# A change to a kernel

A Trainium2 kernel in raw Bass. Each change is traced through the code before it is run; then its result is given, and at the end why.

## The inputs

From the reference program:

~~~python
D_MODEL = 1024
BATCH = 1
SEQ = 256
DEPTH = 4
N_MIXERS = 3
MEM_LEN = 256
BLOCK = 128
ROPE_THETA = 10000.0
NEG = -1e30
LN_EPS = 1e-5
RMS_EPS = 1e-6
A_HEADS = 16
A_KV_HEADS = 4
A_HEAD_DIM = 64
A_WINDOW = 128
LRU_WIDTH = D_MODEL
LRU_BLOCKS = 4
LRU_BLOCK_W = LRU_WIDTH // LRU_BLOCKS
LRU_CONV = 4
LRU_C = 8.0
C_HEADS = 8
C_NOPE = 128
C_ROPE = 64
C_V = 128
C_Q_RANK = 384
C_KV_RANK = 256
X_HEADS = 4
X_HEAD_DIM = D_MODEL // X_HEADS
D_FF = 2816
FFN_CONV = 3
ALPHA = (2.0 * DEPTH) ** 0.25
BETA = (8.0 * DEPTH) ** -0.25
N_A = (DEPTH + 2) // 3
N_B = (DEPTH + 1) // 3
N_C = DEPTH // 3
DEPTH_2 = 2
HEAD_DIM = 64
N_HEADS_TOTAL = D_MODEL // HEAD_DIM
N_MEM_HEADS = 4
N_MIX_HEADS = N_HEADS_TOTAL - N_MEM_HEADS
D_MIX = N_MIX_HEADS * HEAD_DIM
D_MEMQ = N_MEM_HEADS * HEAD_DIM
MEM_TOKENS = 256
CONV_WIDTH = 3
Q_BLOCK = 128
DILATED_BRANCHES = ((128, 1), (512, 4), (2048, 16))
N_MIXERS_2 = 2
N_A_LAYERS = (DEPTH_2 + 1) // 2
N_B_LAYERS = DEPTH_2 // 2
NORM_EPS = 1e-6
def setup_inputs(seed=0):
    out = dict(first_inputs(seed))
    for name, value in second_inputs(seed + 1).items():
        if name != "x":
            out[name + "_2"] = value
    return out
def setup_inputs(seed=0):
    import zlib
    import numpy as np
    out = dict(_drawn_inputs(seed))
    spreads = {}
    factors = {'a_sinks': 4.158,
     'b_conv_b': 6.776,
     'b_b_rgate': 8.0,
     'b_b_igate': 8.0,
     'c_q_norm': 8.0,
     'c_kv_norm': 8.0,
     'f_conv_b': 8.0,
     'norm_mem_2': 4.576,
     'conv_b_2': 2.719}
    for name, (base, spread) in spreads.items():
        noise = np.random.default_rng([zlib.crc32(name.encode()), seed]).standard_normal(out[name].shape)
        drawn = base * np.exp(spread * noise) if base else spread * noise
        out[name] = __import__('jax').numpy.asarray(drawn.astype(out[name].dtype))
    for name, factor in factors.items():
        out[name] = (out[name] * factor).astype(out[name].dtype)
    return out
~~~

## The kernel

This version passes the check below. Parts that the changes do not touch are left out, as marked.

~~~python
from contextlib import ExitStack, contextmanager
import concourse.bass as bass
from concourse import mybir
F32 = mybir.dt.float32
F32R = mybir.dt.float32r
ACT = mybir.ActivationFunctionType
ALU = mybir.AluOpType
AX = mybir.AxisListType.X
P = 128
SEQ = 256
TB = SEQ // P
D = 1024
KT = D // P
DEPTH = 4
DEPTH_2 = 2
ALPHA = (2.0 * DEPTH) ** 0.25
LN_EPS = 1e-5
RMS_EPS = 1e-6
FF = 2816
FT = FF // P
TAPS = 3
A_HEADS, A_KV, HD = 16, 4, 64
C_HEADS, C_NOPE, C_ROPE, C_V, C_QR, C_KVR = 8, 128, 64, 128, 384, 256
X_HEADS, X_HD = 4, 256
LRU_TAPS, LRU_C = 4, 8.0
MIX_HEADS, MEM_HEADS = 12, 4
D_MIX, D_MEMQ = MIX_HEADS * HD, MEM_HEADS * HD
UNIT = 1024
RING = 6
AHEAD = 4
BANK = 512
class Count:
    def __init__(self, prog, name, by=1):
        self.prog, self.by, self.n = prog, by, 0
        self.sem = prog.ctx.enter_context(prog.nc.semaphore(name))
    def up(self, ins):
        ins.then_inc(self.sem, self.by)
        self.n += 1
        return self.now()
    def now(self):
        return (self, self.n, self.prog.loop is not None)
    def at(self, n):
        return (self, n, self.prog.loop is not None)
class Lane:
    def __init__(self, prog, eng, name):
        self.prog, self.eng = prog, eng
        self.done = Count(prog, name)
        self.seen = {}
    def wait(self, *marks):
        for m in marks:
            if isinstance(m, list):
                self.wait(*m)
                continue
            count, n, inside = m
            if n <= 0 and not inside:
                continue
            key = (count, inside)
            if self.seen.get(key, -1) >= n:
                continue
            self.seen[key] = n
            if inside:
                i, per = self.prog.loop
                self.eng.wait_ge(count.sem, i * (per[count] * count.by) + n * count.by)
            else:
                self.eng.wait_ge(count.sem, n * count.by)
    def __call__(self, after, issue):
        self.wait(*after)
        return self.done.up(issue(self.eng))
class Program:
    def __init__(self, nc, ctx):
        self.nc, self.ctx, self.loop = nc, ctx, None
        self.pe = Lane(self, nc.tensor, "pe_done")
        self.act = Lane(self, nc.scalar, "act_done")
        self.dve = Lane(self, nc.vector, "dve_done")
        self.pool = Lane(self, nc.gpsimd, "pool_done")
        self.sp = Lane(self, nc.sync, "sp_done")
        self.lanes = [self.pe, self.act, self.dve, self.pool, self.sp]
    @contextmanager
    def repeat(self, times, per):
        start = {c: c.n for c in per}
        for lane in self.lanes:
            lane.seen = {k: v for k, v in lane.seen.items() if not k[1]}
        with self.nc.Fori(0, times) as i:
            self.loop = (i, per)
            yield i
        self.loop = None
        for c, n in per.items():
            assert c.n - start[c] == n, (c.sem, c.n - start[c], n)
            c.n = start[c] + n * times
        for lane in self.lanes:
            lane.seen = {k: v for k, v in lane.seen.items() if not k[1]}
    def sbuf(self, name, shape, dt=F32):
        return self.ctx.enter_context(self.nc.sbuf_tensor(name, shape, dt))
class Split:
    def __init__(self, prog, name, tiles):
        self.hi = prog.sbuf(name + "_hi", [P, tiles, SEQ], F32R)
        self.lo = prog.sbuf(name + "_lo", [P, tiles, SEQ], F32R)
        self.ready, self.busy = [[]] * tiles, []
class WeightStream:
    def __init__(self, prog, total):
        self.prog, self.total = prog, total
        self.raw = prog.sbuf("w_raw", [P, RING, UNIT])
        self.hi = prog.sbuf("w_hi", [P, RING, UNIT], F32R)
        self.lo = prog.sbuf("w_lo", [P, RING, UNIT], F32R)
        self.landed = [Count(prog, f"w_landed{s}", 16) for s in range(RING)]
        self.hi_done = Count(prog, "w_hi_done")
        self.lo_done = Count(prog, "w_lo_done")
        self.used = Count(prog, "w_used")
        self.next = 0
        self.split_next = 0
        self.hold = None
    def counts(self, units):
        per = {c: units // RING for c in self.landed}
        per.update({self.hi_done: units, self.lo_done: units, self.used: units})
        return per
    def skip(self, units):
        self.next += units
        self.split_next += units
    def split(self):
        v, p = self.split_next, self.prog
        self.split_next += 1
        if v >= self.total and p.loop is None:
            return
        s = v % RING
        p.act.wait(self.landed[s].at(v // RING + 1), self.used.at(v - RING + 1))
        self.hi_done.up(p.nc.scalar.copy(self.hi[:, s, :], self.raw[:, s, :]))
        p.dve.wait(self.hi_done.at(v + 1))
        self.lo_done.up(p.nc.vector.tensor_tensor(
            self.lo[:, s, :], self.raw[:, s, :], self.hi[:, s, :].bitcast(F32), ALU.subtract))
    def catch_up(self):
        last = self.next - 1 + AHEAD
        if self.hold is not None:
            last = min(last, self.hold + RING - 1)
        while self.split_next <= last:
            self.split()
    def take(self, src):
        u, p = self.next, self.prog
        self.next += 1
        s, (_, k, n) = u % RING, src.shape
        p.sp.wait(self.lo_done.at(u - RING + 1))
        self.landed[s].up(p.nc.sync.dma_start(
            self.raw[:, s, 0:k * n].rearrange("p (k n) -> p k n", k=k), src))
        self.catch_up()
        p.pe.wait(self.lo_done.at(u + 1))
        return [t[:, s, 0:k * n].rearrange("p (k n) -> p k n", k=k) for t in (self.hi, self.lo)]
def product(nc, out, stat, mov, first, last):
    nc.tensor.matmul(out, stat[0], mov[0], start=first, stop=False)
    nc.tensor.matmul(out, stat[0], mov[1], start=False, stop=False)
    return nc.tensor.matmul(out, stat[1], mov[0], start=False, stop=last)
def rows(ap, n=P):
    return ap.rearrange("(k p) n -> p k n", p=n)
class Model:
    def __init__(self, nc, ctx, t, total):
# ... lines 154 to 162 left out
        self.psum = ctx.enter_context(nc.psum_tensor("psum", [P, 8, BANK], F32))
# ... lines 164 to 168 left out
        self.xt = Split(p, "xt", KT)
# ... lines 170 to 193 left out
        self.stat = p.sbuf("stat", [P, 2, 4, 4])
# ... lines 195 to 204 left out
    def load(self, dst, src, after=(), count=None):
        if count is None:
            count = self.loads[self.load_turn % len(self.loads)]
            self.load_turn += 1
            self.pool.wait(count.now())
        self.pool.wait(*after)
        with self.nc.allow_non_contiguous_dma(reason="small parameter"):
            ins = self.nc.gpsimd.dma_start(dst, src)
        return count.up(ins)
    def bank(self, wide=False):
        k = self.turn % 8 if wide else 4 + self.turn % 4
        self.turn += 1
        self.pe.wait(*self.bank_free[k])
        return k
# ... lines 219 to 240 left out
        at = 0
# ... lines 242 to 251 left out
    def turn_params(self):
        for src, r, at in self.par_jobs:
            k = self.bank()
            m = self.pe([self.par_loaded, self.consts],
                        lambda e: e.transpose(self.psum[:, k, 0:r], src, self.ident[0:r, 0:r]))
            m = self.act([m], lambda e: e.copy(self.par[:, at:at + r], self.psum[:, k, 0:r]))
            self.bank_free[k] = [m]
        self.par_ready = m
        self.dve.wait(m)
    def cols(self, name, off, n):
        a = self.col[name] + off
        return self.par[:, a:a + n]
    def split_out(self, dst, tiles, src, after=(), scale=None):
        hi, lo = dst.hi[:, tiles, :], dst.lo[:, tiles, :]
        m = self.act([*after, *dst.busy], lambda e: e.copy(hi, src))
        m2 = self.dve([m], lambda e: e.tensor_tensor(lo, src, hi.bitcast(F32), ALU.subtract))
        for j in range(tiles.start, tiles.stop):
            dst.ready[j] = [m2]
        return m2
    def to_features(self, src, ntiles, dst, tile0, after, gain=None, bias=None):
        banks, marks = {}, {}
# ... lines 273 to 310 left out
    def split_scaled(self, dst, f, tiles, nt, m):
        self.fresh_busy[f] = [self.split_out(dst, tiles, self.fresh[:, f, 0:nt, :], [m])]
    def rsqrt(self, src, col, eps, after):
        r = self.norm[:, col:col + 2]
        m = self.dve(after, lambda e: e.tensor_scalar(r, src, eps, None, ALU.add))
        return self.pool([m, self.half_neg], lambda e: e.tensor_tensor(r, r, self.eps_pow[:], ALU.pow))
    def feature_out(self, out, unit, x, x0=0):
        hi, lo = unit
        n = hi.shape[1]
        for k in range(n):
            self.pe.wait(x.ready[x0 + k])
            ins = product(self.nc, out, (hi[:, k, :], lo[:, k, :]),
                          (x.hi[:, x0 + k, :], x.lo[:, x0 + k, :]), k == 0, k == n - 1)
        return ins
    def token_out(self, outs, units, x, ktiles):
        k0 = 0
        for src in units:
# ... lines 328 to 337 left out
        x.busy = [m]
# ... lines 339 to 373 left out
        x.busy = [m]
        return m1
    def project_tokens(self, w, col0, n, x):
        kn = 2 if n > 256 else 4 if n > P else KT
        ks = [self.bank() for _ in range(TB)]
        outs = [self.psum[:, k, 0:n] for k in ks]
        units = [rows(w)[:, j:j + kn, col0:col0 + n] for j in range(0, KT, kn)]
        m = self.token_out(outs, units, x, KT)
        return ks, outs, m
# ... lines 383 to 389 left out
        self.w.hold = self.w.next
        for b in range(TB):
            part_done(b, 0, m)
        units = [self.w.take(src) for src in half(1)]
# ... lines 394 to 404 left out
        self.w.hold = None
        x.busy = [m]
# ... lines 407 to 416 left out
        done = self.dve([m], lambda e: e.tensor_tensor(dst, dst, swap, ALU.add))
        self.swap_busy = [done]
        return m, done
    def turn_half(self, half, ntiles, dst, done):
        m = self.turn_tokens(lambda b, i: self.tok[:, b, half * BANK + i * P:half * BANK + (i + 1) * P],
                             ntiles, dst, [done])
        self.tok_half_busy[half] = self.tok_busy
        return m
    def rotated(self, w, col, n, half, dst, waiting):
        ks, outs, m = self.project_tokens(w, col, n, self.xt)
        for b in range(TB):
            read, done = self.rope(outs[b], n // HD, b, self.tok[:, b, half * BANK:half * BANK + n].rearrange(
                "p (h d) -> p h d", d=HD), [m, *self.tok_half_busy[half]])
            self.bank_free[ks[b]] = [read]
        if waiting is not None:
            self.turn_half(*waiting)
        return (half, n // P, dst, done)
    def turn_tokens(self, src, ntiles, dst, after):
# ... lines 435 to 446 left out
        return m1
    def attend(self, groups, per, score, value, dst, ready, scale=1.0, mask=False, row_add=None,
               sink=None):
        nc = self.nc
# ... lines 451 to 462 left out
        for g in range(len(groups) + 2):
# ... lines 464 to 499 left out
            if scored is not None:
                for i, h in enumerate(heads):
# ... lines 502 to 509 left out
                    m = self.pe.done.up(ins)
                    mt = self.act([m, *pt_busy[s]], lambda v: v.copy(
                        self.pt[:, s, i, 0:width], self.psum[:, k, 0:width]))
                    self.bank_free[k] = [mt]
                scored = (s, heads, tiles, mt)
            current = None
            if g < len(groups):
                s, (heads, tiles) = g % 2, groups[g]
                n = per * TB
                mx, nm, sm, rs = (self.stat[:, s, q, 0:n] for q in range(4))
                sources, es = [], None
                for i, (h, k, m) in enumerate(banks):
                    src = self.psum[:, k, :]
                    if mask:
                        e = self.e[:, s, i, :]
                        if row_add is None:
                            m = self.dve([m], lambda v: v.scalar_tensor_tensor(
                                e[:, 0:width], src[:, 0:width], scale, self.mask[:, 0:width],
                                ALU.mult, ALU.add))
                        else:
                            for b in range(TB):
                                m = self.dve([m], lambda v: v.scalar_tensor_tensor(
# ... lines 532 to 535 left out
                        for b in range(TB):
                            m = self.dve([m] if b == 0 else [], lambda v: v.tensor_reduce(
                                mx[:, TB * i + b:TB * i + b + 1], src[:, keys[b]], AX, ALU.max))
                    else:
                        m = self.dve([m], lambda v: v.tensor_reduce(
                            mx[:, TB * i:TB * i + TB], src.rearrange("p (b n) -> p b n", b=TB), AX, ALU.max))
                    sources.append((src, k))
                if sink is not None:
                    h0 = heads[0] * TB
                    m = self.dve([m], lambda v: v.tensor_tensor(mx, mx, sink[:, h0:h0 + n], ALU.max))
                nm_done = m = self.dve([m], lambda v: v.tensor_scalar(
                    nm, mx, -(1.0 if mask else scale), None, ALU.mult))
                if sink is not None:
                    es = self.small[:, s, 0:n]
                    m = self.dve([m], lambda v: v.tensor_tensor(es, nm, sink[:, h0:h0 + n], ALU.add))
                    self.act([m], lambda v: v.activation(es, es, ACT.Exp))
                for i, (src, k) in enumerate(sources):
                    for b in range(TB):
                        m = self.act([nm_done], lambda v: v.activation(
                            self.e[:, s, i, keys[b]], src[:, keys[b]], ACT.Exp,
                            bias=nm[:, TB * i + b:TB * i + b + 1], scale=1.0 if mask else scale,
                            accum_out=sm[:, TB * i + b:TB * i + b + 1]))
                    if not mask:
# ... lines 559 to 562 left out
    def norm_sink(self, l, k):
        t, busy = self.t, self.row_busy
        ld1 = self.load(self.gain_row[:], t["ln_g"][l, k].partition_broadcast(P), busy)
        ld2 = self.load(self.bias_row[:], t["ln_b"][l, k].partition_broadcast(P))
        self.rows_in = [ld1, ld2]
# ... lines 568 to 570 left out
        def part(b, c, mark):
            cs = slice(c * BANK, (c + 1) * BANK)
            z = self.n_tok[:, b, :]
            if b == TB - 1 and c == 1:
                self.norm_apply(0)
            m = self.dve([mark, *self.x_ready, *self.n_busy], lambda e: e.scalar_tensor_tensor(
                z[:, cs], self.x_tok[:, b, cs], ALPHA, self.psum[:, 2 * b + c, :], ALU.mult, ALU.add))
            self.bank_free[2 * b + c] = [m]
            m = self.dve([m], lambda e: e.bn_stats(stats[:, b, 6 * c:6 * c + 6], z[:, cs]))
            if c == 1:
                m = self.dve([m], lambda e: e.bn_aggr(mv[:, b, :], stats[:, b, :]))
# ... lines 582 to 586 left out
    def norm_apply(self, b):
        m, z, mean, r = self.normed[b]
        self.normed[b] = self.dve([m], lambda e: e.tensor_scalar(z, z, mean, r, ALU.subtract, ALU.mult))
    def norm_finish(self, l, k, last=False):
        idx = l * 3 + k
        self.norm_apply(1)
        done = self.normed[1]
        if not last:
            self.to_features(lambda b, j: self.n_tok[:, b, j * P:(j + 1) * P], KT, self.xt, 0,
                             self.normed, self.cols("ln_g", idx * KT, KT), self.cols("ln_b", idx * KT, KT))
            pe_read = self.pe.done.now()
        for b in range(TB):
            z, x = self.n_tok[:, b, :], self.x_tok[:, b, :]
            m = self.pool([done, *self.rows_in], lambda e: e.tensor_tensor(x, z, self.gain_row[:], ALU.mult))
            m = self.pool([m], lambda e: e.tensor_tensor(x, x, self.bias_row[:], ALU.add))
        self.x_ready = self.row_busy = [m]
        self.n_busy = [m] if last else [m, pe_read]
    def rms(self, src, width, dst, after, col, busy=()):
        before = self.act.done.now()
        squares = self.e[:].rearrange("p a b n -> p (a b n)")
        for b in range(TB):
            m = self.act([*after, before], lambda e: e.activation(
                squares[:, b * D:b * D + width], src(b), ACT.Square,
                accum_out=self.norm[:, col + b:col + b + 1]))
        m = self.dve([m], lambda e: e.tensor_scalar(
            self.norm[:, col:col + 2], self.norm[:, col:col + 2], 1.0 / width, None, ALU.mult))
        r = self.rsqrt(self.norm[:, col:col + 2], col + 2, RMS_EPS, [m])
        for b in range(TB):
            m = self.dve([r, *busy], lambda e: e.tensor_scalar(
                dst(b), src(b), self.norm[:, col + 2 + b:col + 3 + b], None, ALU.mult))
        return m
    def log1p(self, e, s, w, after):
        m = self.dve(after, lambda v: v.tensor_scalar(w, e, 2.0, None, ALU.add))
        m = self.dve([m], lambda v: v.reciprocal(w, w))
        m = self.dve([m], lambda v: v.tensor_tensor(s, e, w, ALU.mult))
        m = self.dve([m], lambda v: v.tensor_tensor(w, s, s, ALU.mult))
        m = self.dve([m], lambda v: v.tensor_scalar(e, w, 1.0 / 15, None, ALU.mult))
        for c in (13, 11, 9, 7, 5, 3):
            m = self.dve([m], lambda v: v.scalar_tensor_tensor(e, e, 1.0 / c, w, ALU.add, ALU.mult))
        m = self.dve([m], lambda v: v.scalar_tensor_tensor(s, e, 1.0, s, ALU.add, ALU.mult))
        return self.dve([m], lambda v: v.tensor_scalar(s, s, 2.0, None, ALU.mult))
    def mem_keys_values(self):
# ... lines 629 to 636 left out
        for c in range(2):
            ks, outs, m = self.project_tokens(t["mem_w_kv"], D + c * BANK, BANK, self.xt)
            for b in range(TB):
                m1 = self.act([m], lambda e: e.copy(self.mem_v[:, b, c * BANK:(c + 1) * BANK], outs[b]))
                self.bank_free[ks[b]] = [m1]
        self.mem_ready = m1
    def load_mask(self, name):
        src = self.t[name]
        self.mask_in = [self.load(self.mask[:, 0:P], src[0:P, 0:P], [self.dve.done.now()]),
                        self.load(self.mask[:, P:P + SEQ], src[P:SEQ, :])]
    def sliding_attention(self, j, part_done):
# ... lines 648 to 650 left out
        m = self.load(self.small[:, 4, 0:A_HEADS], t["a_sinks"][j].partition_broadcast(P))
        sink = self.qrt[:, 0, 0:A_HEADS * TB]
        self.dve([m], lambda e: e.tensor_copy(
            sink.rearrange("p (h b) -> p h b", b=TB),
            self.small[:, 4, 0:A_HEADS].unsqueeze(2).broadcast_to([P, A_HEADS, TB])))
        kw = A_KV * HD
        ks, outs, m = self.project_tokens(w, 2 * BANK, kw, self.xt)
        for b in range(TB):
            keys = self.tok[:, b, 0:2 * kw].rearrange("p (h c d) -> p h c d", c=2, d=HD)
# ... lines 660 to 664 left out
        for c in range(2):
            waiting = self.rotated(w, c * BANK, BANK, 1 - c, self.qt[:, 4 * c:4 * c + 4, :], waiting)
        ks, outs, m = self.project_tokens(w, 2 * BANK + kw, kw, self.xt)
        for b in range(TB):
            m1 = self.act([m], lambda e: e.copy(self.v[:, b, 0:kw], outs[b]))
            self.bank_free[ks[b]] = [m1]
        m = self.turn_half(*waiting)
        self.tok_busy = [self.pe.done.now()]
        def score(h, out):
            p0, n = (h % 2) * HD, h // (A_HEADS // A_KV)
            for b in range(TB):
                o = out(b)
                ins = nc.tensor.matmul(o, self.qt[p0:p0 + HD, h // 2, b * P:(b + 1) * P],
                                       self.kt[p0:p0 + HD, n, 0:o.shape[1]], start=True, stop=True)
            return ins
        def value(h):
            n = h // (A_HEADS // A_KV)
            return [(0, (h % 2) * HD, HD, lambda c: self.v[:, c, n * HD:(n + 1) * HD])]
        self.attend([([2 * g, 2 * g + 1], slice(g, g + 1)) for g in range(A_HEADS // 2)], 2,
                    score, value, self.xt, [m, m1], HD ** -0.5, mask=True, sink=sink)
        self.out_project(t["a_w_o"][j], self.xt, part_done)
    def recurrent_block(self, part_done):
# ... lines 687 to 701 left out
        for j in range(2 * KT):
            k = self.bank()
            out = self.psum[:, k, 0:SEQ]
            unit = self.w.take(rows(w)[:, :, j * P:(j + 1) * P])
            m = self.w.used.up(self.feature_out(out, unit, self.xt))
            if j < KT:
                m = self.act([m], lambda e: e.activation(gate[:, j, :], out, ACT.Gelu_apprx_tanh))
            else:
                i = j - KT
                tap = lambda q: lru(q * KT + i)
# ... lines 712 to 717 left out
            self.bank_free[k] = [m]
        self.xt.busy = [self.w.used.now()]
        self.split_out(self.xt, slice(0, KT), u[:], [m])
        th = self.pt[:].rearrange("p a b (c n) -> p (a b c) n", n=SEQ)
        gates = {}
        for half in range(2):
            for name, dst, bias in (("b_w_rgate", r, b_r), ("b_w_igate", ig, b_i)):
                wg = t[name][0].rearrange("h (k p) n -> p (h k) n", p=P)
                hi, lo = self.w.take(wg[:, 4 * half:4 * half + 4, :])
                for blk in range(2):
                    k = self.bank()
                    out = self.psum[:, k, :].rearrange("p (a n) -> p a n", a=2)
                    for a in range(2):
                        for q in range(2):
                            kt = 4 * half + 2 * blk + q
                            self.pe.wait(self.xt.ready[kt])
                            cs = slice(a * P, (a + 1) * P)
                            ins = product(nc, out[:, a, :], (hi[:, 2 * blk + q, cs], lo[:, 2 * blk + q, cs]),
                                          (self.xt.hi[:, kt, :], self.xt.lo[:, kt, :]), q == 0, q == 1)
                    m = self.w.used.up(ins) if blk == 1 else self.pe.done.up(ins)
                    for a in range(2):
                        jt = 4 * half + 2 * blk + a
# ... lines 740 to 742 left out
            gates[half] = m1
        self.xt.busy = [self.w.used.now()]
        for j in range(KT):
            mt = self.act([gates[1], lam_done], lambda e: e.activation(th[:, j, :], r[:, j, :], ACT.Tanh,
                                                                       scale=pos[:, j:j + 1]))
        halves = [slice(0, KT // 2), slice(KT // 2, KT)]
        roots = []
        for h in halves:
            m = self.dve([gates[1]], lambda e: e.tensor_tensor(ig[:, h, :], ig[:, h, :], u[:, h, :], ALU.mult))
            m = self.dve([mt, m], lambda e: e.tensor_scalar(u[:, h, :], th[:, h, :], 1.0, None, ALU.add))
            m = self.dve([m], lambda e: e.reciprocal(u[:, h, :], u[:, h, :]))
            roots.append(self.dve([m], lambda e: e.tensor_tensor(th[:, h, :], th[:, h, :], u[:, h, :], ALU.mult)))
        for j in range(KT):
            ma = self.act([mt], lambda e: e.activation(r[:, j, :], r[:, j, :], ACT.Exp, scale=neg[:, j:j + 1]))
        roots = [self.act([m], lambda e: e.activation(th[:, h, :], th[:, h, :], ACT.Sqrt, scale=2.0))
                 for h, m in zip(halves, roots)]
        for h, m in zip(halves, roots):
# ... lines 760 to 763 left out
            for q in range(h.start, h.stop, 2):
                qs = slice(q, q + 2)
                m = self.dve([m1], lambda e: e.tensor_tensor(u[:, qs, :], u[:, qs, :], gate[:, qs, :], ALU.mult))
                self.split_out(self.xt, qs, u[:, qs, :], [m])
        self.out_project(t["b_w_o"][0], self.xt, part_done)
    def latent_attention(self, part_done):
# ... lines 770 to 773 left out
        for col, n in ((0, 512), (512, width - 512)):
            ks, outs, m = self.project_tokens(t["c_w_down"][0], col, n, self.xt)
            for b in range(TB):
                m1 = self.act([m, *self.tok_busy], lambda e: e.copy(self.tok[:, b, col:col + n], outs[b]))
                self.bank_free[ks[b]] = [m1]
        self.tok_busy = []
# ... lines 780 to 796 left out
        for g in range(C_HEADS // 2):
# ... lines 798 to 800 left out
            for a in range(2):
                h = 2 * g + a
                hi, lo = self.w.take(wq[:, :, h * hw:(h + 1) * hw])
                self.feature_out(flat[:, a, :], (hi[:, :, 0:C_NOPE], lo[:, :, 0:C_NOPE]), self.xt)
                for b in range(TB):
                    tb = slice(b * P, (b + 1) * P)
                    for q in range(3):
                        ins = product(nc, out[:, b, a * C_ROPE:(a + 1) * C_ROPE],
                                      (self.xt.hi[:, q, tb], self.xt.lo[:, q, tb]),
                                      (hi[:, q, C_NOPE:hw], lo[:, q, C_NOPE:hw]), q == 0, q == 2)
                m = self.w.used.up(ins)
            m1 = self.act([m], lambda e: e.copy(self.qt[:, 2 * g:2 * g + 2, :], flat))
            self.bank_free[kf] = [m1]
            qr = self.tok[:, :, g * P:(g + 1) * P]
# ... lines 815 to 821 left out
        for g in range(C_HEADS // 2):
            hi, lo = self.w.take(wkv[:, :, g * 2 * kvw:(g + 1) * 2 * kvw])
            k = self.bank()
            out = self.psum[:, k, :].rearrange("p (a n) -> p a n", a=2)
            for a in range(2):
                cs = slice(a * kvw, a * kvw + C_NOPE)
                ins = self.feature_out(out[:, a, :], (hi[:, :, cs], lo[:, :, cs]), self.xt, 3)
            m = self.pe.done.up(ins)
            m1 = self.act([m], lambda e: e.copy(self.kt[:, 2 * g:2 * g + 2, :], out))
            self.bank_free[k] = [m1]
            k = self.bank()
            out = self.psum[:, k, :].rearrange("p (b n) -> p b n", b=TB)
            part = lambda a, q: a[:, q, :].rearrange("p (h d) -> p h d", h=2)[:, :, C_NOPE:kvw]
            for b in range(TB):
                tb = slice(b * P, (b + 1) * P)
                for q in range(2):
                    ins = product(nc, out[:, b, :].rearrange("p (h d) -> p h d", h=2),
                                  (self.xt.hi[:, 3 + q, tb], self.xt.lo[:, 3 + q, tb]),
                                  (part(hi, q), part(lo, q)), q == 0, q == 1)
            m = self.w.used.up(ins)
            m1 = self.act([m], lambda e: e.copy(self.v[:, :, g * 2 * C_V:(g + 1) * 2 * C_V], out))
            self.bank_free[k] = [m1]
        self.xt.busy = [m]
        def score(h, out):
            p0 = (h % 2) * C_ROPE
            for b in range(TB):
                tb = slice(b * P, (b + 1) * P)
                o = out(b)
                n = o.shape[1]
                nc.tensor.matmul(o, self.qt[:, h, tb], self.kt[:, h, 0:n], start=True, stop=False)
                ins = nc.tensor.matmul(o, self.qrt[p0:p0 + C_ROPE, h // 2, tb],
                                       self.krt[p0:p0 + C_ROPE, 0:n], start=False, stop=True)
            return ins
        self.attend([([2 * g, 2 * g + 1], slice(2 * g, 2 * g + 2)) for g in range(C_HEADS // 2)], 2, score,
                    lambda h: [(h % 2, 0, C_V, lambda c: self.v[:, c, h * C_V:(h + 1) * C_V])],
                    self.xt, [m1], (C_NOPE + C_ROPE) ** -0.5, mask=True)
        self.out_project(t["c_w_o"][0], self.xt, part_done)
    def cross_attention(self, l, part_done):
        t, nc = self.t, self.nc
        m = self.project_features(t["x_w_q"][l], 0, KT, self.qt, self.xt)
        per_head = X_HD // P
        def score(h, out):
            for b in range(TB):
                for q in range(per_head):
                    ins = nc.tensor.matmul(out(b), self.qt[:, per_head * h + q, b * P:(b + 1) * P],
                                           self.mem_kt[:, per_head * h + q, :],
                                           start=q == 0, stop=q == per_head - 1)
            return ins
        def value(h):
            return [(q, 0, P, (lambda q: lambda c: self.mem_v[:, c, h * X_HD + q * P:h * X_HD + (q + 1) * P])(q))
                    for q in range(per_head)]
        self.attend([([h], slice(per_head * h, per_head * (h + 1))) for h in range(X_HEADS)], 1,
                    score, value, self.xt, [m, self.mem_ready], X_HD ** -0.5)
        self.out_project(t["x_w_o"][l], self.xt, part_done)
    def seed_accumulators(self):
        for k in range(4):
            self.pe.wait(self.zeros_done, *self.bank_free[k])
            self.nc.tensor.matmul(self.psum[:, k, :], self.zeros[:, 0:P], self.zeros[:], start=True,
                                  stop=False, skip_group_check=True)
    def feed_forward(self, up, down, params, silu_half):
        nc, w, psum = self.nc, self.w, self.psum
        up, down = rows(up), rows(down)
        c0 = self.col[params]
        conv, act_out = self.qt, self.kt
        hid = self.hid
        for k in range(4, 8):
            self.pe.wait(*self.bank_free[k])
        V, A = self.dve.done, self.act.done
        v0, a0 = V.n, A.n
        VT, AT = 6, 4
        def conv_tile(m, i):
            s = m % 2
            off = (lambda q: slice(c0 + q, c0 + q + 1)) if i is None else \
                  (lambda q: bass.ds(i * 2 + (c0 + q), 1))
            col = (lambda q: self.par[:, off(q)])
            out = psum[:, 4 + s, :].rearrange("p (a n) -> p a n", a=2)
            self.pe.wait(V.at(v0 + VT * (m - 2) + 4))
            if m == 0:
                out = [out[:, 0, :], psum[:, 6, 0:SEQ]]
                units = [w.take(up[:, :, half * FT * P:half * FT * P + P]) for half in range(2)]
                for k in range(KT):
                    self.pe.wait(self.xt.ready[k])
                    for half, (hi, lo) in enumerate(units):
                        ins = product(nc, out[half], (hi[:, k, :], lo[:, k, :]),
                                      (self.xt.hi[:, k, :], self.xt.lo[:, k, :]), k == 0, k == KT - 1)
                        if k == KT - 1:
                            made = w.used.up(ins)
            else:
                out = [out[:, 0, :], out[:, 1, :]]
                for half in range(2):
                    c = slice((half * FT + m) * P, (half * FT + m + 1) * P) if i is None else \
                        bass.ds(i * (2 * P) + (half * FT + m) * P, P)
                    unit = w.take(up[:, :, c])
                    made = w.used.up(self.feature_out(out[half], unit, self.xt))
            self.act.wait(made, V.at(v0 + VT * (m - 2) + 5))
            for half in range(2):
                t = half * FT + m
                base = self.act([], lambda e: e.activation(
                    conv[:, 2 * s + half, :], out[half], ACT.Identity,
                    scale=col((TAPS - 1) * 2 * FT + t), bias=col(TAPS * 2 * FT + t)))
            self.dve.wait(base)
            order = (silu_half, 1 - silu_half)
            for d in range(1, TAPS):
                for half in order:
                    t = half * FT + m
                    cv = conv[:, 2 * s + half, :]
                    self.dve([V.at(V.n - 1)] if d > 1 else [], lambda e: e.scalar_tensor_tensor(
                        cv[:, d:SEQ], out[half][:, 0:SEQ - d], col((TAPS - 1 - d) * 2 * FT + t),
                        cv[:, d:SEQ], ALU.mult, ALU.add))
            conv_done = V.now()
            sil, prod = act_out[:, s, :], act_out[:, 2 + s, :]
            ms = self.act([V.at(V.n - 1)], lambda e: e.activation(sil, conv[:, 2 * s + silu_half, :], ACT.Silu))
            mp = self.dve([ms, conv_done], lambda e: e.tensor_tensor(
                prod, sil, conv[:, 2 * s + 1 - silu_half, :], ALU.mult))
            hi, lo = hid.hi[:, s, :], hid.lo[:, s, :]
            mh = self.act([mp, made], lambda e: e.copy(hi, prod))
            return self.dve([mh], lambda e: e.tensor_tensor(lo, prod, hi.bitcast(F32), ALU.subtract))
        def down_tile(m, i, last=False):
            s = m % 2
            rowsel = slice(m, m + 1) if i is None else bass.ds(i * 2 + m, 1)
            hi, lo = w.take(down[:, rowsel, :])
            self.pe.wait(V.at(v0 + VT * (m + 1)))
            marks = []
            for b in range(TB):
                if last and b > 0:
                    marks.append(self.pe.done.up(ins))
                tb = slice(b * P, (b + 1) * P)
                for c in range(2):
                    cs = slice(c * BANK, (c + 1) * BANK)
                    mov = (hi[:, 0, cs], lo[:, 0, cs])
                    stat = (hid.hi[:, s, tb], hid.lo[:, s, tb])
                    for q, (x, y) in enumerate(((0, 0), (0, 1), (1, 0))):
                        ins = nc.tensor.matmul(psum[:, 2 * b + c, :], stat[x], mov[y], start=False,
                                               stop=last and q == 2, skip_group_check=True)
            return [*marks, w.used.up(ins)]
        self.act.wait(V.at(v0))
        conv_tile(0, None)
        per = w.counts(RING)
        per.update({V: 2 * VT, A: 2 * AT})
        with self.p.repeat((FT - 2) // 2, per) as i:
            for m in (1, 2):
                conv_tile(m, i)
                down_tile(m - 1, i)
        self.w.skip((FT - 2) // 2 * RING - RING)
        conv_tile(FT - 1, None)
        down_tile(FT - 2, None)
        m = down_tile(FT - 1, None, last=True)
        self.xt.busy = [m[-1]]
        for k in range(4, 8):
            self.bank_free[k] = [V.now()]
        return m
    def norm_to_features(self, src, gain, after):
        m = self.rms(lambda b: src[:, b, :], D, lambda b: self.n_tok[:, b, :], after, 8,
                     self.n_busy)
        self.to_features(lambda b, j: self.n_tok[:, b, j * P:(j + 1) * P], KT, self.xt, 0, [m, m], gain)
        self.n_busy = [self.pe.done.now()]
    def add_part(self, b, c, mark):
        h = self.x_tok[:, b, c * BANK:(c + 1) * BANK]
        m = self.dve([mark, *self.x_ready], lambda e: e.tensor_tensor(h, h, self.psum[:, 2 * b + c, :], ALU.add))
        self.bank_free[2 * b + c] = [m]
        if b == TB - 1 and c == 1:
            self.x_ready = [m]
    def second_memory_norm(self):
        m = self.load(self.tok[:], rows(self.t["mem_2"]), [*self.tok_busy])
        tok = lambda b: self.tok[:, b, :]
        return self.rms(tok, D, tok, [m], 12)
    def second_memory_features(self, l, done):
        self.to_features(lambda b, j: self.tok[:, b, j * P:(j + 1) * P], KT, self.xt, 0, [done, done],
                         self.cols("norms_2", (DEPTH_2 + l) * KT, KT))
        self.tok_busy = [self.pe.done.now()]
    def second_memory(self, l):
        w = self.t["w_mem_kv_2"][l]
        self.project_features(w, 0, D_MEMQ // P, self.mem_kt, self.xt)
        ks, outs, m = self.project_tokens(w, D_MEMQ, D_MEMQ, self.xt)
        for b in range(TB):
            m1 = self.act([m], lambda e: e.copy(self.mem_v[:, b, 0:D_MEMQ], outs[b]))
            self.bank_free[ks[b]] = [m1]
        self.mem_ready = m1
    def small_attention(self, heads, qt, kt, v, tile0, ready, **how):
        nc = self.nc
        extra = how.pop("extra", None)
        def score(h, out):
            p0 = (h % 2) * HD
            for b in range(TB):
                o = out(b)
                ins = nc.tensor.matmul(o, qt[p0:p0 + HD, h // 2, b * P:(b + 1) * P],
                                       kt[p0:p0 + HD, h // 2, 0:o.shape[1]], start=True, stop=extra is None)
                if extra is not None:
                    ins = extra(h, p0, o)
            return ins
        self.attend([([2 * g, 2 * g + 1], slice(tile0 + g, tile0 + g + 1)) for g in range(heads // 2)], 2,
                    score, lambda h: [(0, (h % 2) * HD, HD, lambda c: v[:, c, h * HD:(h + 1) * HD])],
                    self.xt, ready, **how)
    def values_2(self, w, col0):
        for c, n in ((0, BANK), (BANK, D_MIX - BANK)):
            ks, outs, m = self.project_tokens(w, col0 + c, n, self.xt)
            for b in range(TB):
                m1 = self.act([m], lambda e: e.copy(self.v[:, b, c:c + n], outs[b]))
                self.bank_free[ks[b]] = [m1]
        return m1
    def forgetting_attention(self):
# ... lines 1023 to 1030 left out
        self.project_features(w, 0, tiles, self.qt, self.xt, scale=HD ** -0.5)
# ... lines 1032 to 1035 left out
        H = MIX_HEADS
# ... lines 1037 to 1043 left out
        m = self.log1p(ab, s, w8, [m])
        m = self.dve([m, m1], lambda e: e.tensor_tensor(lf, neg, s, ALU.subtract))
        m2 = self.project_features(w, 3 * D_MIX + H, D_MEMQ // P, self.qrt, self.xt)
        k = self.bank()
        self.pe.wait(m, l0, one)
        out = self.psum[:, k, 0:2 * H]
        nc.tensor.matmul(out[:, 0:H], tri, lf[:, 0:H], start=True, stop=True)
        nc.tensor.matmul(out[:, H:2 * H], tri, lf[:, H:2 * H], start=True, stop=False)
        m = self.pe.done.up(nc.tensor.matmul(out[:, H:2 * H], ones, lf[:, 0:H], start=False, stop=True))
        csum = self.norm[:, 8:8 + 2 * H]
        m3 = self.dve([m], lambda e: e.tensor_copy(csum, out))
# ... lines 1055 to 1061 left out
        m = self.turn_tokens(lambda b, i: neg_c[:, b, :], 1, self.krt[:].unsqueeze(1), [m4])
        def minus_c(h, p0, out):
            return nc.tensor.matmul(out, self.ident[p0:p0 + HD, p0 + h:p0 + h + 1].broadcast_to([HD, P]),
                                    self.krt[p0:p0 + HD, 0:out.shape[1]], start=False, stop=True)
        self.small_attention(MIX_HEADS, self.qt, self.kt, self.v, 0, [m, m2], mask=True, extra=minus_c,
                             row_add=lambda h, b: csum[:, b * H + h:b * H + h + 1])
        self.row_busy = [self.pe.done.now()]
    def dilated_attention(self):
        t = self.t
        w = t["w_in_dil_2"][0]
        self.load_mask("c_mask_dilated")
        waiting, half = None, 0
        self.tok_half_busy = [self.tok_busy, self.tok_busy]
        for part, dst in ((0, self.qt), (1, self.kt)):
            for c, n in ((0, BANK), (BANK, D_MIX - BANK)):
                waiting = self.rotated(w, part * D_MIX + c, n, half, dst[:, c // P:(c + n) // P, :], waiting)
                half = 1 - half
        self.values_2(w, 2 * D_MIX)
        self.turn_half(*waiting)
        m = self.project_features(w, 3 * D_MIX, D_MEMQ // P, self.qrt, self.xt)
        self.small_attention(MIX_HEADS, self.qt, self.kt, self.v, 0, [m], scale=HD ** -0.5, mask=True)
    def build(self):
        t, p = self.t, self.p
        self.hid = Split(p, "hid", 2)
        self.mem_keys_values()
        self.turn_params()
        self.to_features(lambda b, j: self.x_tok[:, b, j * P:(j + 1) * P], KT, self.xt, 0, self.x_ready * 2)
        self.x_ready.append(self.pe.done.now())
        kinds = [self.sliding_attention, lambda j, f: self.recurrent_block(f),
                 lambda j, f: self.latent_attention(f)]
        for l in range(DEPTH):
            last = l == DEPTH - 1
            kinds[l % 3](l // 3, self.norm_sink(l, 0))
            self.norm_finish(l, 0)
            self.cross_attention(l, self.norm_sink(l, 1))
            self.seed_accumulators()
            self.norm_finish(l, 1)
            if last:
                mem_tok = self.second_memory_norm()
            sink = self.norm_sink(l, 2)
            m = self.feed_forward(t["f_w_up"][l], t["f_w_down"][l], ("f", l), 0)
            if last:
                self.second_memory_features(0, mem_tok)
            for b in range(TB):
                for c in range(2):
                    sink(b, c, m[b])
            self.norm_finish(l, 2, last)
        for l in range(DEPTH_2):
            self.second_memory(l)
            self.norm_to_features(self.x_tok, self.cols("norms_2", l * KT, KT), self.x_ready)
            if l % 2 == 0:
                self.forgetting_attention()
            else:
                self.dilated_attention()
            self.small_attention(MEM_HEADS, self.qrt, self.mem_kt, self.mem_v, D_MIX // P,
                                 [self.mem_ready], scale=HD ** -0.5)
            self.out_project(t["w_out_2"][l], self.xt, self.add_part)
            self.seed_accumulators()
            self.norm_to_features(self.x_tok, self.cols("norms_2", (2 * DEPTH_2 + l) * KT, KT), self.x_ready)
            if l < DEPTH_2 - 1:
                mem_tok = self.second_memory_norm()
            m = self.feed_forward(t["w_up_2"][l], t["w_down_2"][l], ("g", l), 1)
            if l < DEPTH_2 - 1:
                self.second_memory_features(l + 1, mem_tok)
            for b in range(TB):
                for c in range(2):
                    self.add_part(b, c, m[b])
        m0 = self.load(self.gain_row[:], t["norm_final_2"].partition_broadcast(P), self.row_busy)
        m = self.rms(lambda b: self.x_tok[:, b, :], D, lambda b: self.n_tok[:, b, :], self.x_ready, 8,
                     self.n_busy)
        for b in range(TB):
            z = self.n_tok[:, b, :]
            m1 = self.dve([m, m0], lambda e: e.tensor_tensor(z, z, self.gain_row[:], ALU.mult))
        self.finish(self.n_tok, [m1])
    def finish(self, src, after):
        self.units = self.w.next
        self.sp.wait(*after)
        m = self.stores.up(self.nc.sync.dma_start(rows(self.t["out"]), src[:]))
        self.sp.wait(m)
def two_stacks_kernel(nc, tensors, total_units):
    with ExitStack() as ctx:
        t = dict(tensors)
        for name in ("x", "mem", "mem_2", "out"):
            t[name] = t[name].rearrange("a s d -> (a s) d")
        model = Model(nc, ctx, t, total_units)
        model.build()
        return model.units
_INS = ["x", "mem", "a_w_qkv", "a_sinks", "a_w_o", "b_w_in", "b_conv_w", "b_conv_b", "b_w_rgate",
        "b_b_rgate", "b_w_igate", "b_b_igate", "b_lambda", "b_w_o", "c_w_down", "c_q_norm", "c_kv_norm",
        "c_w_uq", "c_w_ukv", "c_w_o", "mem_w_kv", "x_w_q", "x_w_o", "f_w_up", "f_conv_w", "f_conv_b",
        "f_w_down", "ln_g", "ln_b", "mem_2", "norm_mix_2", "norm_mem_2", "norm_ffn_2", "w_in_fox_2",
        "b_forget_2", "w_in_dil_2", "w_mem_kv_2", "w_out_2", "w_up_2", "conv_w_2", "conv_b_2",
        "w_down_2", "norm_final_2"]
UNITS = 635
def shape_constants():
    import numpy as np
    f = np.float32
    i, j = np.arange(SEQ)[:, None], np.arange(SEQ)[None, :]
    d = i - j
    inv = (f(1.0) / (f(10000.0) ** (np.arange(0, HD, 2, dtype=f) / f(HD)))).astype(f)
    ang = np.arange(SEQ, dtype=f)[:, None] * inv[None, :]
    cos, sin = np.cos(ang).astype(f), np.sin(ang).astype(f)
    neg = f(-1e30)
    count = ((d >= 0) & (d <= 128)).astype(int) + ((d >= 0) & (d % 4 == 0)) + ((d >= 0) & (d % 16 == 0))
    return {
        "c_ident": np.eye(P, dtype=f),
        "c_triangle": np.triu(np.ones((P, P), dtype=f)),
        "c_cos": np.concatenate([cos, cos], 1),
        "c_sin": np.concatenate([-sin, sin], 1),
        "c_mask_window": np.where((d >= 0) & (d < 128), f(0), neg).astype(f),
        "c_mask_causal": np.where(d >= 0, f(0), neg).astype(f),
        "c_mask_dilated": np.where(count > 0, np.log(np.maximum(count, 1)), neg).astype(f),
    }
def kernel(**inputs):
    import numpy as _np
    import concourse.bacc as _bacc
    from concourse import mybir as _mybir
    from concourse.bass_utils import run_bass_kernel_spmd as _run
    nc = _bacc.Bacc("TRN2", target_bir_lowering=False, num_devices=1)
    arrays, tensors = {}, {}
    for name, a in [(n, inputs[n]) for n in _INS] + list(shape_constants().items()):
        a = _np.ascontiguousarray(a)
        arrays[f"in_{name}_dram"] = a
        tensors[name] = nc.dram_tensor(f"in_{name}_dram", a.shape, _mybir.dt.from_np(a.dtype),
                                       kind="ExternalInput").ap()
    tensors["out"] = nc.dram_tensor("out_0_dram", (1, SEQ, D), F32, kind="ExternalOutput").ap()
# ... lines 1188 to 1191 left out
~~~

## The check

Each version is built for the chip and then run in the instruction-level simulator with its race detector on. The run must end, and the outputs must be finite and agree with the reference within bounds. A version can fail by a data race, a semaphore race, a deadlock, NaN or inf, wrong values, a read of memory that it has not written, or a refusal by the build. The simulator fills memory that was never written with NaN and refuses most reads of bytes that still belong to an earlier tile.

## Change 1, to the kernel above

~~~diff
--- before.py
+++ after.py
@@ -895,7 +895,8 @@
                   (lambda q: bass.ds(i * 2 + (c0 + q), 1))
             col = (lambda q: self.par[:, off(q)])
             out = psum[:, 4 + s, :].rearrange("p (a n) -> p a n", a=2)
-            self.pe.wait(V.at(v0 + VT * (m - 2) + 4))
+            if m >= 2:
+                self.pe.wait(V.at(v0 + VT * (m - 2) + 4))
             if m == 0:
                 out = [out[:, 0, :], psum[:, 6, 0:SEQ]]
                 units = [w.take(up[:, :, half * FT * P:half * FT * P + P]) for half in range(2)]
@@ -913,7 +914,10 @@
                         bass.ds(i * (2 * P) + (half * FT + m) * P, P)
                     unit = w.take(up[:, :, c])
                     made = w.used.up(self.feature_out(out[half], unit, self.xt))
-            self.act.wait(made, V.at(v0 + VT * (m - 2) + 5))
+            freed = [down_tile(m - 2, i)] if m >= 2 else []
+            self.act.wait(made)
+            if m >= 2:
+                self.act.wait(V.at(v0 + VT * (m - 2) + 5))
             for half in range(2):
                 t = half * FT + m
                 base = self.act([], lambda e: e.activation(
@@ -934,42 +938,51 @@
             mp = self.dve([ms, conv_done], lambda e: e.tensor_tensor(
                 prod, sil, conv[:, 2 * s + 1 - silu_half, :], ALU.mult))
             hi, lo = hid.hi[:, s, :], hid.lo[:, s, :]
-            mh = self.act([mp, made], lambda e: e.copy(hi, prod))
-            return self.dve([mh], lambda e: e.tensor_tensor(lo, prod, hi.bitcast(F32), ALU.subtract))
-        def down_tile(m, i, last=False):
+            mh = self.act([mp, *freed], lambda e: e.copy(hi, prod))
+            self.dve([mh], lambda e: e.tensor_tensor(lo, prod, hi.bitcast(F32), ALU.subtract))
+        def down_tile(m, i):
             s = m % 2
             rowsel = slice(m, m + 1) if i is None else bass.ds(i * 2 + m, 1)
             hi, lo = w.take(down[:, rowsel, :])
             self.pe.wait(V.at(v0 + VT * (m + 1)))
-            marks = []
             for b in range(TB):
-                if last and b > 0:
-                    marks.append(self.pe.done.up(ins))
-                tb = slice(b * P, (b + 1) * P)
                 for c in range(2):
-                    cs = slice(c * BANK, (c + 1) * BANK)
-                    mov = (hi[:, 0, cs], lo[:, 0, cs])
-                    stat = (hid.hi[:, s, tb], hid.lo[:, s, tb])
-                    for q, (x, y) in enumerate(((0, 0), (0, 1), (1, 0))):
-                        ins = nc.tensor.matmul(psum[:, 2 * b + c, :], stat[x], mov[y], start=False,
-                                               stop=last and q == 2, skip_group_check=True)
-            return [*marks, w.used.up(ins)]
+                    ins = down_part(s, (hi, lo), b, c, False)
+            return w.used.up(ins)
+        def down_part(s, unit, b, c, last):
+            cs, tb = slice(c * BANK, (c + 1) * BANK), slice(b * P, (b + 1) * P)
+            stat = (hid.hi[:, s, tb], hid.lo[:, s, tb])
+            for x, y in ((0, 0), (0, 1), (1, 0)):
+                ins = nc.tensor.matmul(psum[:, 2 * b + c, :], stat[x], unit[y][:, 0, cs], start=False,
+                                       stop=last and x == 1, skip_group_check=True)
+            return ins
         self.act.wait(V.at(v0))
         conv_tile(0, None)
+        conv_tile(1, None)
         per = w.counts(RING)
         per.update({V: 2 * VT, A: 2 * AT})
         with self.p.repeat((FT - 2) // 2, per) as i:
-            for m in (1, 2):
+            for m in (2, 3):
                 conv_tile(m, i)
-                down_tile(m - 1, i)
         self.w.skip((FT - 2) // 2 * RING - RING)
-        conv_tile(FT - 1, None)
-        down_tile(FT - 2, None)
-        m = down_tile(FT - 1, None, last=True)
-        self.xt.busy = [m[-1]]
+        w.hold = w.next
+        units = [w.take(down[:, m:m + 1, :]) for m in (FT - 2, FT - 1)]
+        marks = []
+        for b in range(TB):
+            for c in range(2):
+                for m in (FT - 2, FT - 1):
+                    self.pe.wait(V.at(v0 + VT * (m + 1)))
+                    ins = down_part(m % 2, units[m - FT + 2], b, c, m == FT - 1)
+                    if b == TB - 1 and c == 1:
+                        marks.append(w.used.up(ins))
+                if b < TB - 1 or c == 0:
+                    marks.append(self.pe.done.up(ins))
+        w.hold = None
+        marks = [marks[0:2], [marks[2], marks[4]]]
+        self.xt.busy = [marks[-1][-1]]
         for k in range(4, 8):
             self.bank_free[k] = [V.now()]
-        return m
+        return marks
     def norm_to_features(self, src, gain, after):
         m = self.rms(lambda b: src[:, b, :], D, lambda b: self.n_tok[:, b, :], after, 8,
                      self.n_busy)
@@ -1104,7 +1117,7 @@
                 self.second_memory_features(0, mem_tok)
             for b in range(TB):
                 for c in range(2):
-                    sink(b, c, m[b])
+                    sink(b, c, m[b][c])
             self.norm_finish(l, 2, last)
         for l in range(DEPTH_2):
             self.second_memory(l)
@@ -1125,7 +1138,7 @@
                 self.second_memory_features(l + 1, mem_tok)
             for b in range(TB):
                 for c in range(2):
-                    self.add_part(b, c, m[b])
+                    self.add_part(b, c, m[b][c])
         m0 = self.load(self.gain_row[:], t["norm_final_2"].partition_broadcast(P), self.row_busy)
         m = self.rms(lambda b: self.x_tok[:, b, :], D, lambda b: self.n_tok[:, b, :], self.x_ready, 8,
                      self.n_busy)
~~~

### Trace

1. The hunks, in order.
 - Hunk 1: the PE wait for PSUM bank 4+s in `conv_tile` becomes conditional on `m >= 2`.
 - Hunk 2: `conv_tile` calls `down_tile(m - 2, i)` after its own matmuls and keeps the mark in `freed`; the ACT wait on V is conditional.
 - Hunk 3: the `hid.hi` copy waits on `freed` instead of `made`; `down_tile` loses `last`; `down_part` is new; tile 1 is peeled before the loop; the loop runs m = 2, 3; the tail takes two down units under `w.hold` and interleaves them by bank, returning marks per (b, c).
 - Hunks 4 and 5: the consumers use `m[b][c]`.

2. Removed waits for m = 0, 1. The old targets were `v0-8`, `v0-2` on PE and `v0-7`, `v0-1` on ACT, all below v0. ACT still runs `self.act.wait(V.at(v0))`, and PE waits `bank_free[4..7]` before tile 0. Banks 4, 5 and 6 are therefore free. Closed.

3. Loop indices. FT = 22, so there are 10 trips. Trip i handles conv tiles 2+2i and 3+2i: 2, 3 first, 10, 11 at i = 4, and 20, 21 at i = 9. Weight columns use `i * (2 * P) + (half * FT + m) * P`, and parameter columns `i * 2 + ...`, so both match. Down tiles are 2i and 2i+1, ending at 19; the tail covers 20 and 21.

4. Do the counts for V and A match? One conv tile makes four taps, one product and one `lo`: 6 on V. It makes two bases, Silu and the hi copy: 4 on A. Per trip that is 12 and 8, as declared. At i, the PE bank wait for m = 2 is `v0 + 4 + 12i`, the fourth tap of tile 2i. The down wait is `v0 + 6 + 12i`, the `lo` of tile 2i. After the loop V is at v0+12+120 = v0+132, and the tail asks 126 and 132. These agree.

5. Is `hid` slot s overwritten while PE still reads it? The copy for tile m waits for `used` of down tile m-2, which has the same parity. The `lo` write follows `mh`. For m = 0, 1 `freed` is empty, but ACT has already waited on `made`, a later PE instruction than all reads of the previous feed-forward; the tensor engine page of the Trainium skill says matmuls complete in program order. No hole here.

6. Conv and `act_out` slots: the ACT wait `V.at(v0 + VT*(m-2) + 5)` covers the product of tile m-2, which read conv and `sil`. `prod` of m-2 is read by the hi copy and by `lo`; `lo` waited on `mh`, and DVE waits on `ms` after it. Sound.

7. Tail marks. The appends are pe(0,0), pe(0,1), pe(1,0), used for tile 20, used for tile 21: five entries. `[marks[0:2], [marks[2], marks[4]]]` maps (1,1) to tile 21's mark. Each unit's `used` falls on its last matmul. `stop=last and x == 1` is the third product, as before. DVE reads one bank while PE writes another. Correct.

8. Weight stream, units. Let base be the first unit of a feed-forward. Prologue takes are base..base+3; the loop takes 6 per trip, base+4..base+63; the tail takes base+64 and base+65. The total of 66 equals 3·22, so the numbering of later units is unchanged.

9. Weight stream, splits. `take` increments `next`, then `catch_up` runs to `last = self.next - 1 + AHEAD`, which is u+4 for take(u). After the prologue `split_next` is base+8.
 - Trip 0: take base+4 splits base+8, and so on until take base+9 splits base+13. Six splits per trip, so the repeat assertion holds.
 - Trip 4: splits base+32..base+37.
 - Trip 9: splits base+62..base+67.
 Before the change, only tile 0 was ahead of the loop. The last trip's takes ended at base+61, and its splits ended at base+65, the last unit of this feed-forward. Now the loop's splits run two units past it.

10. Does that matter when another phase follows? ACT in the last trip waits for `landed` of base+66 and base+67. SP issues those loads after only `lo_done` of base+60 and base+61, and it has no dependence on the later ACT work. The split waits for `used` of base+60 and base+61, which are conv tile 20's second up unit and down tile 18, both earlier PE work (down tile 18 is issued inside conv tile 20). No cycle forms. The tail's hold permits up to base+69, whose `used` requirement is base+63, down tile 19: also earlier.

11. And at the last feed-forward, the second stack's l = 1? After it, `build` does only a `load` on pool, `rms`, a multiply and `finish`; no `take` follows. So base+65 is the last unit ever loaded; with `UNITS = 635` that is 634, and base+66 = 635, base+67 = 636.
 The guard is `if v >= self.total and p.loop is None: return`. Inside `repeat`, `p.loop` is set, so the guard never skips. The body is traced once, with first-trip numbers base+8..base+13, and replayed by the register i.

12. Following that to the machine. At i = 9, within conv tile 20's down take (take base+62), ACT reaches `p.act.wait(self.landed[s].at(v // RING + 1), ...)` for v = 635: s = 5, count 106, semaphore 1696. Slot 5 is loaded by units 5, 11, ..., 629: 105 loads, 1680. No DMA for unit 635 exists in the program. The SP queue after unit 634 has only the output store, which waits on DVE's final multiply.
 ACT is in order, so it never reaches the base activation of tile 20. DVE then waits for `base`, PE for tile 20's `lo` before its tail products, and SP for the result. Nothing can raise the semaphore. The argument does not depend on the exact total, since the missing load is missing in any case.

13. Remaining places. `down_part` operands are the same kinds as before: `unit[y][:, 0, cs]` is 512 columns, one bank. The hid, PSUM and mark consumers in hunks 4 and 5 agree with the returned nested list. The left-out parts of `norm_sink` and `part` need not be guessed at; the printed signature takes one mark.

14. Weighing. No earlier race or illegal operand was found in the changed code; the first six feed-forwards keep their waits supplied because later units exist. The one fault is certain on every schedule: the final loop trip of the last feed-forward waits on ACT for a weight load that is never issued. The forecast is a hang in the simulator.

Verdict before the run: it deadlocks (chance of passing: 4 in 100).

### Result

The version deadlocked.

~~~text
DeadlockException: Deadlock detected!
simulate(): machine quiescent with 42 timeline(s) still parked — deadlock:
  core 0 I-15263: parked on SemWait { wait: SyncWait { sync_type: semaphore, id: 110, ant_name: Some("w_landed5"), wait_mode: sem_ge_reg, wait_value: None, wait_reg: Some("Activation_tmp_14982") }, receive_overhead_ns: 8 }
  core 0 I-15267: parked on SemWait { wait: SyncWait { sync_type: semaphore, id: 111, ant_name: Some("w_hi_done"), wait_mode: sem_ge_reg, wait_value: None, wait_reg: Some("DVE_tmp_15264") }, receive_overhead_ns: 7 }
  core 0 I-15445: parked on SemWait { wait: SyncWait { sync_type: semaphore, id: 102, ant_name: Some("dve_done"), wait_mode: sem_ge_imm, wait_value: Some(1983), wait_reg: None }, receive_overhead_ns: 29 }
[cut]
~~~

## Trying a fix

Step 11 holds and identifies the fault. ACT is parked on `w_landed5`, the load of unit 635, which has no DMA; DVE is parked on the matching `w_hi_done`. Peeling `conv_tile(1, None)` set it off. The fix tried here makes the splits inside the loop end at base+65 again.

~~~diff
--- before.py
+++ after.py
@@ -958,6 +958,8 @@
             return ins
         self.act.wait(V.at(v0))
+        w.hold = w.next
         conv_tile(0, None)
         conv_tile(1, None)
+        w.hold += RING
         per = w.counts(RING)
         per.update({V: 2 * VT, A: 2 * AT})
~~~

The first hold stops the prologue's splits at base+5. Raised by `RING`, it gives the traced trip exactly six splits, base+6 to base+11, so the counts match and trip 9 ends at base+65. Every taken unit is split before its PE use, and each split needs only earlier `used` marks. The tail runs outside the loop, where the guard works. The remaining risk is a race that the hang hid. Chance of passing: 90 in 100.

The patched version passed the check.

The pass confirms the cure in the simulator with its race detector on; the patched version was not run on a chip. The peeled tile, the interleaved tail and the per-bank marks all stay. What is given up is lookahead: the last two takes of each trip split nothing, so a trip ends two units split ahead instead of four. The two hold lines were tested only together.

## Why change 1 failed

A wait needs an increment that some instruction issues; the rule comes from the code. The guard `if v >= self.total and p.loop is None: return` skips nothing inside `repeat`. Before the change only the position of the loop protected these lines: two units were taken ahead of it, so its last split was base+65. A chip would hang too: the Trainium skill's page on hangs lists unsatisfiable semaphore waits. Not run there.

The trace in hindsight. Steps 9 and 11 decided it, with step 12's count of the loads on slot 5.

Step 10: "conv tile 20's second up unit and down tile 18" is false; base+60 is down tile 18 and base+61 is tile 21's first up unit.

Step 12: "conv tile 20's down take (take base+62)" is false; base+62 is tile 21's second up take. So "never reaches the base activation of tile 20" should be tile 21, and PE's unmet tail wait is for tile 21's `lo`, not "tile 20's `lo`". "DVE then waits for `base`" is false; it parks first on `w_hi_done`.

Step 14: "the first six feed-forwards" is false; six exist, so five precede the failing one.

Step 11: "does only a `load` on pool, `rms`, a multiply and `finish`" leaves out the four `add_part` calls that come first; they take no unit, so "no `take` follows" stands. "Step 11 holds" in the section on the fix is right for the missing loads and the guard, not for that list.

The pass of the patched version bears out that the two extra splits were the only fault the check met.

To carry over. When work is peeled ahead of a hardware loop whose body prefetches, recount the furthest unit the last trip touches in the final use of the loop, and check whether the end-of-stream guard can act inside the loop.
